# A change to a kernel

A Trainium2 kernel in Tile. Each change is traced through the code before it is run; then its result is given, and at the end why.

## The inputs

From the reference program:

~~~python
D_MODEL = 1024
BATCH = 1
SEQ = 128
DEPTH = 1
DEC_BATCH = 1
DEC_SEQ = 512
PAST_LEN = 256
GRID_W = 64
HEAD_DIM = 64
MIX_A = D_MODEL // 2
MIX_B = D_MODEL // 4
MIX_C = D_MODEL - MIX_A - MIX_B
N_HEADS_A = MIX_A // (2 * HEAD_DIM)
KEY_DIM_B = HEAD_DIM
VAL_DIM_B = HEAD_DIM
N_HEADS_B = MIX_B // VAL_DIM_B
N_HEADS_C = MIX_C // HEAD_DIM
N_KV_C = N_HEADS_C // 2
GQA_GROUP = N_HEADS_C // N_KV_C
D_FF = 4 * D_MODEL
Q_BLOCK = 128
CHUNK = 64
ROPE_THETA = 10000.0
ROPE_AXIS_PAIRS = HEAD_DIM // 4
ALPHA = (2 * DEPTH) ** 0.25
BETA = (8 * DEPTH) ** -0.25
LN_EPS = 1e-6
RMS_EPS = 1e-6
F_MIN = 1e-6
PROJ_SIZES = (MIX_A, MIX_A, MIX_A,
              N_HEADS_B * KEY_DIM_B, N_HEADS_B * KEY_DIM_B,
              N_HEADS_B * KEY_DIM_B,
              N_HEADS_B * VAL_DIM_B, N_HEADS_B * VAL_DIM_B,
              MIX_C, N_KV_C * HEAD_DIM, N_KV_C * HEAD_DIM)
N_IN = sum(PROJ_SIZES)
kernel_name = 'hybrid_diffusion_diffattn_hgrn2_gqa_step'
~~~

The reference program's inputs, by name, type and shape:

~~~text
x_prompt: float32 [1, 128, 1024]
x_sample: float32 [1, 512, 1024]
cache_a_k: float32 [1, 1, 256, 4, 2, 64]
cache_a_v: float32 [1, 1, 256, 4, 128]
cache_c_k: float32 [1, 1, 256, 2, 64]
cache_c_v: float32 [1, 1, 256, 2, 64]
state_b_fwd: float32 [1, 1, 4, 64, 64]
state_b_bwd: float32 [1, 1, 4, 64, 64]
c: float32 [1, 1024]
c_ctx: float32 [1024]
w_ada: float32 [1, 1024, 6144]
b_ada: float32 [1, 6144]
w_in: float32 [1, 1024, 3328]
w_out: float32 [1, 1024, 1024]
lam_q1: float32 [1, 64]
lam_k1: float32 [1, 64]
lam_q2: float32 [1, 64]
lam_k2: float32 [1, 64]
subln_g: float32 [1, 128]
lb_logits_fwd: float32 [1, 256]
lb_logits_bwd: float32 [1, 256]
gnorm_g: float32 [1, 64]
qnorm_g: float32 [1, 64]
knorm_g: float32 [1, 64]
ln1_g: float32 [1, 1024]
ln1_b: float32 [1, 1024]
ln2_g: float32 [1, 1024]
ln2_b: float32 [1, 1024]
w_ff1: float32 [1, 1024, 4096]
w_ff2: float32 [1, 4096, 1024]
~~~

## The kernel

This version passes the check below. Parts that the changes do not touch are left out, as marked.

~~~python
import itertools
import math
from contextlib import ExitStack
import numpy as np
import concourse.bass as bass
import concourse.tile as tile
from concourse import mybir
from concourse._compat import with_exitstack
F32 = mybir.dt.float32
F32R = mybir.dt.float32r
U8 = mybir.dt.uint8
AF = mybir.ActivationFunctionType
ALU = mybir.AluOpType
AX = mybir.AxisListType
PSUM = bass.MemoryType.PSUM
P = 128
D = 1024
NK = D // P
NTOK = 640
NT = NTOK // P
# ... lines 21 to 24 left out
HD = 64
NHA = 4
NHB = 4
DFF = 4 * D
NF = DFF // P
HALF = NTOK // 2
ALPHA = 2.0 ** 0.25
# ... lines 32 to 38 left out
CH = 64
# ... lines 40 to 44 left out
NWS = 5
NWR = 2
WPOS = (0, 1, 3, 5)
COL_QA, COL_KA, COL_VA = 0, 512, 1024
COL_QB, COL_FF, COL_FB, COL_IB = 1536, 1792, 2048, 2304
COL_C = 2816
# ... lines 51 to 53 left out
def hybrid_layer_kernel(ctx: ExitStack, tc: tile.TileContext, T):
    nc = tc.nc
    V, A, G, PE = nc.vector, nc.scalar, nc.gpsimd, nc.tensor
    A.preload_act_table_set("natural_log_exp_and_others")
    const = ctx.enter_context(tc.tile_pool(name="const", bufs=1))
    right = ctx.enter_context(ExitStack())
    wp = right.enter_context(tc.tile_pool(name="wp", bufs=NWS, side="right"))
# ... lines 61 to 63 left out
    ident = ctile("ident", [P, P])
    sel = ctile("sel", [P, 2 * P], F32R)
    grows = ctile("grows", [P, D], F32R)
    eps = ctile("eps", [P, 1])
# ... lines 68 to 72 left out
    def split(hi, lo, src):
        A.copy(hi, src)
        V.tensor_tensor(lo, src, f32(hi), op=ALU.subtract)
    def wslots(name, src, cols, kper, row0=0, nslot=None, swap=False, pool=wp):
        n = sum(w for _, w in cols)
        nslot = nslot or NK // kper
        out = []
        for s in range(nslot):
            raw = pool.tile([P, kper * n], F32, tag="wr", name=f"{name}_r{s}", bufs=NWR)
            lo = pool.tile([P, kper * n], F32R, tag="wl", name=f"{name}_l{s}", bufs=NWS)
            hi = pool.tile([P, kper * n], F32R, tag="wh", name=f"{name}_h{s}", bufs=NWS)
            lv = lo.rearrange("p (k n) -> p k n", n=n)
            rv = raw.rearrange("p (k n) -> p k n", n=n)
            off = 0
            r0 = row0 + s * kper * P
            for c0, w in cols:
                nc.sync.dma_start(
                    rv[:, :, off : off + w],
                    src[r0 : r0 + kper * P, c0 : c0 + w].rearrange("(k p) n -> p k n", p=P),
                )
                off += w
            hv = hi.rearrange("p (k n) -> p k n", n=n)
            if swap:
                for k in range(kper):
                    h_, l_ = (v[:, k, 0:256].rearrange("p (h d c) -> p d h c", d=2, h=2) for v in (hv, lv))
                    split(h_, l_, rv[:, k, 0:256].rearrange("p (d h c) -> p d h c", d=2, h=2))
                if n > 256:
                    split(hv[:, :, 256:n], lv[:, :, 256:n], rv[:, :, 256:n])
            else:
                split(hi, lo, raw)
            for k in range(kper):
                out.append((hv[:, k, :], lv[:, k, :]))
        return out
    def mm3(ps, s, m, start, stop):
        PE.matmul(ps, s[0], m[0], start=start, stop=False)
        PE.matmul(ps, s[0], m[1], start=False, stop=False)
        PE.matmul(ps, s[1], m[0], start=False, stop=stop)
# ... lines 110 to 112 left out
    def ada_rows(r, ps, parts, bias=None):
# ... lines 114 to 137 left out
    NXT, NMISC, NADA = 1, 1, 1
    pp = startps.enter_context(tc.tile_pool(name="startps", bufs=1, space=PSUM, reuse_waits="tile"))
    with ExitStack() as sctx:
        sp = sctx.enter_context(tc.tile_pool(name="startsb", bufs=1, reuse_waits="tile"))
# ... lines 142 to 164 left out
        def ada_load(j):
            parts = []
            for s in range(2):
                raw = sp.tile([P, 4, 2, P], F32, tag="adar0", name=f"adaw{j}_{s}", bufs=12)
# ... lines 169 to 187 left out
        acc = [pp.tile([P, 512], F32, tag=f"acc{i}", name=f"acc{i}") for i in range(5)]
# ... lines 189 to 199 left out
        with tc.manual_schedule(engines={mybir.EngineType.PE}):
            for j in range(NK):
# ... lines 202 to 227 left out
                pm = pp.tile([P, 512], F32, tag="misc", name=f"psm{j}", bufs=NMISC)
# ... lines 229 to 243 left out
    p1 = big.enter_context(tc.tile_pool(name="p1", bufs=1, reuse_waits="tile"))
# ... lines 245 to 255 left out
    for i, kind in enumerate("bbq"):
        dst = b_tile(i) if kind == "b" else p1t("u4", [P, NTOK], name="b_q0")
        for sl, ps in ((slice(0, 384), acc[i][:, 0:384]), (slice(384, NTOK), acc[3 + i // 2][:, i % 2 * 256 : i % 2 * 256 + 256])):
# ... lines 259 to 267 left out
    pps = big.enter_context(tc.tile_pool(name="p1ps", bufs=2, space=PSUM, reuse_waits="tile"))
# ... lines 269 to 323 left out
        A.activation(t, t, AF.Exp, scale=-1.0)
        A.activation(t, t, AF.Ln, bias=one)
        A.activation(t, t, AF.Exp, scale=-1.0)
# ... lines 327 to 338 left out
        ps = ps_mm(f"ps{name}{a}")
# ... lines 340 to 354 left out
        V.tensor_tensor(q, q, t, op=ALU.mult)
    def tok_gemm(name, c0, dst, eng):
        wk = wslots(f"w{name}", T["w_in"], ((c0, 256),), 4)
# ... lines 358 to 372 left out
    for st in sts:
# ... lines 374 to 378 left out
    def b_scores(h):
# ... lines 380 to 382 left out
        src = bq[h // 2][(h % 2) * HD : (h % 2 + 1) * HD, :]
# ... lines 384 to 388 left out
        st = sts[h % 2]
# ... lines 390 to 399 left out
        V.tensor_tensor(qhat, qhat, q, op=ALU.mult)
        khts = []
        for p0, npair in GROUPS:
# ... lines 403 to 414 left out
            pt = ps_o(f"pskht{h}{p0}")
# ... lines 416 to 420 left out
            def blocks(dst, kt, qt, w, first, rows_=slice(0, P)):
                for i in range(n // w):
                    o = i * w % P
                    tc_ = slice(i * w, (i + 1) * w)
                    c0 = i * w // P * CH + i * w % CH
# ... lines 426 to 466 left out
    def b_state(h, parts):
        hc, att, qhat, dec, st, stn, khts = parts
# ... lines 469 to 488 left out
    def b_out(h, parts):
        hc, att, qhat, dec, st, stn, khts = parts
# ... lines 491 to 493 left out
        with tc.manual_schedule(engines={mybir.EngineType.PE}):
# ... lines 495 to 503 left out
    def b_final():
# ... lines 505 to 507 left out
        g1 = gb.rearrange("p t v -> p (t v)")
# ... lines 509 to 512 left out
        A.activation(ss, ss, AF.Ln, scale=1.0 / HD, bias=eps)
        A.activation(ss, ss, AF.Exp, scale=-0.5)
# ... lines 515 to 518 left out
        V.tensor_tensor(sq, sq, g1, op=ALU.mult)
        V.tensor_tensor(o1, o1, sq, op=ALU.mult)
        for i in range(2):
            pt = ps_s(f"psbt{i}")
# ... lines 523 to 534 left out
        V.tensor_tensor(dst, dst, tmp, op=ALU.add)
# ... lines 536 to 543 left out
        g.src = (ck, cv)
# ... lines 545 to 549 left out
        for dst, src in zip((g.ck, g.cv), g.src):
# ... lines 551 to 564 left out
        for lo, n, srcs in ((0, NLAT, [z[:, g.kcol : g.kcol + P] for z in g.z[1:]]),
                            (NLAT, NPAST, [g.ck[:, 0, :], g.ck[:, 1, :]])):
# ... lines 567 to 573 left out
    def queries(g, pairs):
        if not hasattr(g, "q"):
            g.q = {}
        for j, (col, ms) in enumerate(pairs):
# ... lines 578 to 580 left out
            for hf, (tag, m) in enumerate(ms):
                qd = p1t(g.qtags[tag], [P, NLAT], F32R, name=f"q{g.name}{tag}")
                ql = p1t(g.ltags[tag], [P, NLAT], F32R, name=f"ql{g.name}{tag}")
                src = pq[hf * HD : (hf + 1) * HD, :]
# ... lines 585 to 601 left out
        ps = ps_s(f"pss{name}")
        qs = slice((t - 1) * P, t * P)
        for lo, n in ((0, 512), (512, 256)):
# ... lines 605 to 611 left out
    def transpose_p(pr, name):
        tags = ("u4", "u5", "a_vh", "a_vl") if name[0] == "C" else ("u4", "u5")
        pT = p1t(tags[next(pt_count) % len(tags)], [P, NKC, P], name=f"pT{name}")
        for s in range(2):
            pt = ps_o(f"pst{name}{s}")
            for c in range(3):
                PE.transpose(pt[:, c * P : (c + 1) * P], pr[:, (3 * s + c) * P : (3 * s + c + 1) * P], ident)
            dst = pT[:, 3 * s : 3 * s + 3, :].rearrange("p c t -> p (c t)")
            if s:
                V.tensor_copy(dst, pt[:, 0:384])
            else:
                A.copy(dst, pt[:, 0:384])
        return pT
    def av(po, g, pT, c0, n):
        for c in range(NKC):
            PE.matmul(po, pT[:, c, :], vals(g, c, c0, n), start=(c == 0), stop=(c == NKC - 1))
    pt_count = itertools.count()
    p_count = itertools.count()
    def a_gemm(h):
# ... lines 631 to 633 left out
        wk = wslots(f"wa{h}", T["w_in"], [(c + h * P, P) for c in (COL_QA, COL_KA, COL_VA)], 2)
        def tile_(t):
            ps = ps_mm(f"psA{h}{t}")
            for k in range(NK):
                mm3(ps[:, 0:384], xcols(k, t * P, P), wk[k], k == 0, k == NK - 1)
            if t == 0:
                z = z_tile(g, t)
                A.copy(z[:, 0:384], ps[:, 0:384])
                nc.gpsimd.dma_start(T["new_a_k"][:, h * P : (h + 1) * P], z[:, P : 2 * P])
                nc.gpsimd.dma_start(T["new_a_v"][:, h * P : (h + 1) * P], z[:, 2 * P : 3 * P])
            else:
                z = z_tile(g, t)
                rope(z[:, 0:256], ps[:, 0:256], z[:, 256:512], t - 1, 4)
                A.copy(z[:, 256:384], ps[:, 256:384])
            g.z.append(z)
        g.tiles = [lambda t=t: tile_(t) for t in range(NT)]
# ... lines 650 to 653 left out
    def a_norm(g, h):
        A.activation(g.ss, g.ss, AF.Ln, scale=1.0 / P, bias=epsA)
        A.activation(g.ss, g.ss, AF.Exp, scale=-0.5)
        for lo, hi in ((0, 1), (1, NT)):
            po = ps_o(f"psao{h}{lo}")
            for t in range(lo, hi):
                V.tensor_scalar(g.o[:, t, :], g.o[:, t, :], g.ss[:, t : t + 1], None, op0=ALU.mult)
                PE.transpose(po[:, (t - lo) * P : (t - lo + 1) * P], g.o[:, t, :], ident)
            A.mul(mixed[:, blk[h], lo * P : hi * P], po[:, 0 : (hi - lo) * P], subc)
    def a_ctx(g, h):
        ps = ps_s(f"pscs{h}").rearrange("p (m k) -> p m k", m=2)
        for m in range(2):
            r = slice(m * HD, (m + 1) * HD)
# ... lines 667 to 671 left out
        for m in range(2):
            A.activation(pr[:, m * P : (m + 1) * P], ps[:, m, 0:P], AF.Exp, bias=nm[:, m : m + 1],
                         accum_out=sm[:, m : m + 1])
        V.reciprocal(sm, sm)
        V.tensor_tensor(sm, sm, cvec, op=ALU.mult)
        V.tensor_scalar(pr[:, P : 2 * P], pr[:, P : 2 * P], sm[:, 1:2], None, op0=ALU.mult)
        V.scalar_tensor_tensor(pr[:, 0:P], pr[:, 0:P], sm[:, 0:1], pr[:, P : 2 * P], op0=ALU.mult, op1=ALU.add)
        pt = ps_o(f"psct{h}")
        PE.transpose(pt[:, 0:P], pr[:, 0:P], ident)
        A.copy(pr[:, 2 * P : 3 * P], pt[:, 0:P])
# ... lines 682 to 685 left out
    def a_prep(g, h):
        queries(g, [(0, ((2 * (h % 2), 0), (2 * (h % 2) + 1, 1)))])
        keys(g)
        g.o = p1t(("ao", "ao2")[h % 2], [P, NT, P], name=f"ao{h}")
        g.ss = p1t("ass", [P, NT], bufs=2, name=f"ass{h}")
        g.rs = {}
    def a_unit(g, h, t):
        nm = f"A{h}{t}"
        def s1():
# ... lines 695 to 699 left out
            V.scalar_tensor_tensor(pr[0], pr[1], rs[:, 2:3], pr[0], op0=ALU.mult, op1=ALU.add)
            g.rs[t] = rs
            return pr[0]
        def s3(pT):
# ... lines 704 to 707 left out
            if t == NT - 1:
                a_norm(g, h)
        return s1, s3, nm
    def pipeline(units, pre, post):
        prs, pts = {}, {}
        for n in range(len(units) + 2):
            for f in pre.get(n, ()):
                f()
            if n < len(units):
                prs[n] = units[n][0]()
            m = n - 1
            if 0 <= m < len(units):
                pts[m] = transpose_p(prs.pop(m), units[m][2])
            m = n - 2
            if 0 <= m < len(units):
                units[m][1](pts.pop(m))
            for f in post.get(n, ()):
                f()
    def c_gemm():
# ... lines 727 to 729 left out
        wk = wslots("wc", T["w_in"], ((COL_C, 512),), 2)
        def tile_(t):
            ps = ps_mm(f"psC{t}")
            for k in range(NK):
                mm3(ps, xcols(k, t * P, P), wk[k], k == 0, k == NK - 1)
# ... lines 735 to 737 left out
            V.tensor_reduce(ss, sq.rearrange("p (g v) -> p g v", v=HD), axis=AX.X, op=ALU.add)
            A.activation(ss, ss, AF.Ln, scale=1.0 / HD, bias=eps)
            A.activation(ss, ss, AF.Exp, scale=-0.5)
# ... lines 741 to 749 left out
            for lo, n, gg in ((0, 4, qng), (256, 2, kng)):
                zz = zn[:, lo : lo + n * HD].rearrange("p (g v) -> p g v", v=HD)
                V.tensor_tensor(zz, zz, gg.rearrange("p (o v) -> p o v", o=1).to_broadcast([P, n, HD]), op=ALU.mult)
            if t == 0:
                A.copy(z[:, 384:512], ps[:, 384:512])
                nc.gpsimd.dma_start(T["new_c_k"], z[:, 256:384])
                nc.gpsimd.dma_start(T["new_c_v"], z[:, 384:512])
            else:
                rt = p1t("tmp", [P, GMAX], bufs=3, name=f"rt{t}")
                rope(z[:, 0:384], zn, rt, t - 1, 6)
                A.copy(z[:, 384:512], ps[:, 384:512])
            g.z.append(z)
        g.tiles = [lambda t=t: tile_(t) for t in range(NT)]
        return g
    def c_ctx(g):
        ps = ps_s("psccs").rearrange("p (n k) -> p n k", n=2)
        for j in range(4):
            n = j // 2
            r = slice(n * HD, (n + 1) * HD)
# ... lines 769 to 773 left out
        for j in range(4):
            A.activation(pr[:, j * P : (j + 1) * P], ps[:, j // 2, (j % 2) * P : (j % 2 + 1) * P], AF.Exp, bias=nm[:, j : j + 1],
# ... lines 776 to 779 left out
        pt = ps_o("pscct")
        for j in range(4):
            PE.transpose(pt[:, j * P : (j + 1) * P], pr[:, j * P : (j + 1) * P], ident)
        A.copy(pr, pt)
        po = ps_o("pscco")
        for j in range(4):
            v0 = g.vcol + (j // 2) * HD
            r = slice(j % 2 * HD, (j % 2 + 1) * HD)
            PE.matmul(po[r, j // 2 * P : (j // 2 + 1) * P], g.z[0][:, v0 : v0 + HD], pr[:, j * P : (j + 1) * P],
                      start=True, stop=True)
        A.copy(mixed[:, 6:8, 0:P], po[:, 0:256].rearrange("p (i n) -> p i n", i=2))
    def c_ctx_qk(g):
# ... lines 792 to 794 left out
        for i, c in enumerate((0, P, 256)):
            PE.transpose(pc[:, i * P : (i + 1) * P], g.z[0][:, c : c + P], ident)
        A.copy(g.cqk[:, 2, :], pc[:, 256:384])
        A.mul(g.cqk[0:HD, 0, :], pc[0:HD, 0:P], QSCALE)
        A.mul(g.cqk[0:HD, 1, :], pc[HD:P, 0:P], QSCALE)
        A.mul(cq[HD:P, 0, :], pc[0:HD, P : 2 * P], QSCALE)
        A.mul(cq[HD:P, 1, :], pc[HD:P, P : 2 * P], QSCALE)
# ... lines 802 to 805 left out
    def c_unit(g, t, j):
        nm = f"C{t}{j}"
        def s1():
# ... lines 809 to 813 left out
        def s3(pT):
# ... lines 815 to 820 left out
            for c in range(NKC):
                v = vals(g, c, n * HD, HD)
                for r, w in ((slice(0, HD), g.pT), (slice(HD, P), pT)):
                    PE.matmul(g.po[r, n * P : (n + 1) * P], v, w[:, c, :], start=(c == 0), stop=(c == NKC - 1))
            if j == 3:
                A.copy(mixed[:, 6:8, t * P : (t + 1) * P], g.po[:, 0:256].rearrange("p (i n) -> p i n", i=2))
        return s1, s3, nm
    brow = const.tile([P, 2 * P], F32, tag="brow", name="brow")
    G.memset(brow, 0.0)
    def ada_part(c0, ps, r, bias=None):
        parts = []
        for s, tag in enumerate(("wh", "wl")):
            raw = wp.tile([P, 4, 256], F32, tag=tag, name=f"wad{c0}_{s}", bufs=NWS)
            nc.sync.dma_start(raw, T["w_ada"][s * 512 : (s + 1) * 512, c0 : c0 + 256].rearrange("(k p) n -> p k n", p=P))
            parts += [raw[:, k, :] for k in range(4)]
        ada_rows(r, ps, parts, bias)
    def ada_cols(c0, dst, k0, bias, r):
        pm = ps_mm(f"psada{c0}")
        ada_part(c0, pm, r)
        pm = pm[:, 256:260]
        for i in range(2):
            PE.matmul(pm[:, 2 * i : 2 * i + 2], r[:, i * P : (i + 1) * P], selc, start=True, stop=True)
        for i in range(2):
            V.tensor_scalar(dst[:, k0 + i, :], pm[:, 2 * i : 2 * i + 2], colc[:, bias + k0 + i : bias + k0 + i + 1], None, op0=ALU.add)
    def gate_part(c0, getps, r, i, parts=None, ps=None):
        for p in (0, 16):
            nc.gpsimd.dma_start(brow[p : p + 2, :], T["b_ada"][:, c0 : c0 + 256].to_broadcast([2, 256]))
        if parts is None:
            ada_part(c0, getps(f"psadag{c0}"), r, brow)
        else:
            ada_rows(r, ps, parts, brow)
        g = grows[:, i * 256 : (i + 1) * 256]
        A.copy(g, r)
        V.scalar_tensor_tensor(g, f32(g), lows, r, op0=ALU.mult, op1=ALU.add)
    gr, parts, tok, wks = {}, {}, {}, {}
    def scores(h):
        parts[h] = b_scores(h)
    def load(name):
        if name == "q1":
            wks[name] = wslots("wq1", T["w_in"], ((COL_QB + P, P),), 8)
        elif name == "fb2":
            wks[name] = wslots("wfb2", T["w_in"], ((COL_FF + P, P), (COL_FB + P, P)), 4, swap=True)
        elif name == "ib":
            tok[name] = tok_gemm("ib", COL_IB, ib, A.copy)
        elif name == "gb":
            tok[name] = tok_gemm("gb", COL_IB + 256, gb, A.copy)
        else:
            gr[0] = a_gemm(0)
    def start(h):
        gr[h] = a_gemm(h) if h < NHA else c_gemm()
    def tiles(h, *ts):
        for t in ts:
# ... lines 873 to 886 left out
    def ada(i, tag):
        r = p1t(tag, [P, 2 * P], name=f"ada{i}")
        if i < 8:
            c, dst, bias = ((3, sh2, 21), (4, sc2, 29))[i // 4]
            ada_cols(c * D + i % 4 * 256, dst, i % 4 * 2, bias, r)
        else:
            gate_part(2 * D + i % 4 * 256, ps_mm, r, i % 4)
    gates(0)
    load("ib")
# ... lines 896 to 899 left out
    load("fb2")
# ... lines 901 to 907 left out
    load("q1")
    b_state(0, parts[0])
    gates(2)
    scores(1)
    load("gb")
# ... lines 913 to 916 left out
    b_out(0, parts[0])
    tok["gb"](4)
    b_state(1, parts[1])
# ... lines 920 to 923 left out
    b_out(1, parts[1])
# ... lines 925 to 928 left out
    load("a0")
# ... lines 930 to 934 left out
    b_state(2, parts[2])
# ... lines 936 to 939 left out
    b_state(3, parts[3])
    lam_()
    gr[0].tiles[4]()
    b_out(2, parts[2])
    prep(0)
    prep_ctx(0)
    nu = NT - 1
    units = [None] * (NHA * nu + 4 * nu)
    pre, post = {}, {}
    for h in range(NHA):
        for t in range(1, NT):
            n = h * nu + t - 1
            pre.setdefault(n, []).append(lambda n=n, h=h, t=t: units.__setitem__(n, a_unit(gr[h], h, t)))
    def put(n, *fs):
        post.setdefault(n, []).extend(fs)
    put(0, lambda: b_out(3, parts[3]))
# ... lines 956 to 973 left out
    put(8, lambda: start(3))
    put(8, lambda: tiles(3, 0))
    put(8, lambda: tiles(3, 1))
    put(9, lambda: tiles(3, 2))
    put(9, lambda: tiles(3, 3))
    put(10, lambda: tiles(3, 4))
    put(10, lambda: prep(3))
    put(10, lambda: prep_ctx(3))
    put(13, lambda: start(4))
    put(13, lambda: tiles(4, 0))
    put(13, lambda: tiles(4, 1))
    put(13, lambda: tiles(4, 2))
    put(13, lambda: tiles(4, 3))
    put(13, lambda: tiles(4, 4))
    put(14, lambda: prep(4))
    put(16, lambda: queries(gr[NHA], [(P, ((2, 1), (3, 1)))]))
    put(18, lambda: prep_ctx(4))
    put(19, lambda: ada(11, "b_k0"))
    put(20, lambda: ada(8, "b_k0"))
    for t in range(1, NT):
        for j in range(4):
            n = NHA * nu + (t - 1) * 4 + j
            pre.setdefault(n, []).append(lambda n=n, t=t, j=j: units.__setitem__(n, c_unit(gr[NHA], t, j)))
    pipeline(units, pre, post)
    a2 = ctile("a2", [P, NK, 2])
    b2 = ctile("b2", [P, NK, 2])
    for v in range(2):
        V.tensor_tensor(a2[:, :, v], sc2[:, :, v], colc[:, 0:8], op=ALU.mult)
        V.tensor_tensor(b2[:, :, v], sc2[:, :, v], colc[:, 8:16], op=ALU.mult)
# ... lines 1003 to 1012 stand in the diff
            split(mparts[lo][0][:, k], mparts[lo][1][:, k], mixed[:, blk[k], lo : lo + n])
    def mcols(k, t):
        h, l = mparts[0 if t < 3 else 384]
        c = t % 3 * P
        return (h[:, k, c : c + P], l[:, k, c : c + P])
    big.close()
    xnp = ctx.enter_context(tc.tile_pool(name="xnp", bufs=1, reuse_waits="tile"))
    xn = xnp.tile([P, NT, D], F32, tag="xn", name="xn")
# ... lines 1021 to 1027 stand in the diff
    psums = ctx.enter_context(ExitStack())
    fps = [psums.enter_context(tc.tile_pool(name="outps", bufs=8, space=PSUM, reuse_waits="tile"))]
# ... lines 1030 to 1049 stand in the diff
        return out
    def small(tag, shape, name, bufs=2):
        return rowp.tile(shape, F32, tag=tag, name=name, bufs=bufs)
    def residual(t, n, ps, grow, alpha):
        sl = slice(n * 512, (n + 1) * 512)
        g = grow[1 if t == 0 else 0]
        tmp = small("t2k", [P, 512], f"rt{alpha}{t}{n}", 3)
        V.tensor_tensor(tmp, ps, g, op=ALU.mult)
        if alpha is None:
            V.tensor_tensor(xn[:, t, sl], xn[:, t, sl], tmp, op=ALU.add)
        else:
            V.scalar_tensor_tensor(xn[:, t, sl], xn[:, t, sl], alpha, tmp, op0=ALU.mult, op1=ALU.add)
    stats = {}
    def half_stats(t, n, tagn):
        if n == 0:
            stats[t] = rowp.tile([P, 2, 6], F32, tag=f"bs{t}", name=f"bs{tagn}{t}")
        V.bn_stats(stats[t][:, n, :], xn[:, t, n * 512 : (n + 1) * 512])
    def mean_rstd(t, tagn):
        mv = small("mv", [P, 3], f"mv{tagn}{t}")
        V.bn_aggr(mv[:, 0:2], stats[t])
        A.activation(mv[:, 1:2], mv[:, 1:2], AF.Ln, bias=eps)
# ... lines 1071 to 1131 stand in the diff
            r = get(f"{nm}{q}")
# ... lines 1133 to 1296 stand in the diff
    l1 = [[hp.tile([P, NTOK], F32, tag=f"hid{NF - 8 + 2 * i + q}", name=f"{nm}{q}")[:, 0:512] for q in range(2)]
          for i, nm in enumerate(("ln1_g", "ln1_b"))]
    def alpha_rows():
        for i, nm in enumerate(("ln1_g", "ln1_b")):
            for q in range(2):
                nc.gpsimd.dma_start(l1[i][q], T[nm][:, q * 512 : (q + 1) * 512].to_broadcast([P, 512]))
                A.mul(l1[i][q], l1[i][q], ALPHA)
        for t in range(NT):
            for q in range(2):
                sl = slice(q * 512, (q + 1) * 512)
                V.tensor_tensor(xn[:, t, sl], xn[:, t, sl], l1[0][q], op=ALU.mult)
                V.tensor_tensor(xn[:, t, sl], xn[:, t, sl], l1[1][q], op=ALU.add)
        for i in range(NF - 8, NF - 4):
# ... lines 1310 to 1319 stand in the diff
                nc.sync.dma_start(raw, T["w_ff2"][i * P : (i + 2) * P, n * 512 : (n + 1) * 512].rearrange("(k p) n -> p k n", p=P))
                wk = [ep.tile([P, 2, 512], F32R, tag=f"w{p}{w % NWS}", name=f"wg{n}_{i}{p}") for p in "hl"]
                split(*wk, raw)
            if n == 0 and i in parked:
                nc.sync.dma_start(hid[i], parked[i])
            g = next(gs)
            hh, hl = (ep.tile([P, NTOK], F32R, tag=f"g{p}{g % 8}", name=f"g{p}{n}{i}") for p in "hl")
            split(hh, hl, hid[i])
            if n == 0 and m == 9:
                alpha_rows()
            wall.append([p[:, i % 2] for p in wk])
            hall.append((hh, hl))
            if m < last:
# ... lines 1333 to 1339 stand in the diff
        for t in range(NT):
            ts_ = slice(t * P, (t + 1) * P)
            for m in range(last, NF):
                mm3(acc[t], (hall[m][0][:, ts_], hall[m][1][:, ts_]), wall[m], False, m == NF - 1)
            residual(t, n, acc[t], g2r, None)
            half_stats(t, n, "b")
            if n == 1:
                nmu, rstd = mean_rstd(t, "b")
                for q in range(2):
                    sl = slice(q * 512, (q + 1) * 512)
                    V.scalar_tensor_tensor(xn[:, t, sl], xn[:, t, sl], nmu, l2[0][q], op0=ALU.add, op1=ALU.mult)
                for q in range(2):
                    sl = slice(q * 512, (q + 1) * 512)
                    V.scalar_tensor_tensor(xn[:, t, sl], xn[:, t, sl], rstd, l2[1][q], op0=ALU.mult, op1=ALU.add)
                    dst = T["y_prompt"] if t == 0 else T["y_sample"][(t - 1) * P : t * P, :]
                    nc.sync.dma_start(dst[:, sl], xn[:, t, sl])
_SHAPES = {
    "x_prompt": (128, 1024), "x_sample": (512, 1024),
    "cache_a_k": (256, 512), "cache_a_v": (256, 512), "cache_c_k": (256, 128), "cache_c_v": (256, 128),
    "state_b_fwd": (4, 64, 64), "state_b_bwd": (4, 64, 64), "c": (8, 128), "c_ctx": (8, 128),
    "w_ada": (1024, 6144), "b_ada": (1, 6144), "w_in": (1024, 3328), "w_out": (1024, 1024),
    "lam_q1": (1, 64), "lam_k1": (1, 64), "lam_q2": (1, 64), "lam_k2": (1, 64), "subln_g": (1, 128),
    "lb_logits_fwd": (4, 64), "lb_logits_bwd": (4, 64), "gnorm_g": (1, 64), "qnorm_g": (1, 64),
    "knorm_g": (1, 64), "ln1_g": (1, 1024), "ln1_b": (1, 1024), "ln2_g": (1, 1024), "ln2_b": (1, 1024),
    "w_ff1": (1024, 4096), "w_ff2": (4096, 1024),
}
_OUTS = [
    ("y_prompt", (128, 1024), (1, 128, 1024)), ("y_sample", (512, 1024), (1, 512, 1024)),
    ("new_a_k", (128, 512), (1, 1, 128, 4, 2, 64)), ("new_a_v", (128, 512), (1, 1, 128, 4, 128)),
    ("new_c_k", (128, 128), (1, 1, 128, 2, 64)), ("new_c_v", (128, 128), (1, 1, 128, 2, 64)),
    ("new_state_fwd", (4, 64, 64), (1, 1, 4, 64, 64)), ("new_state_bwd", (4, 64, 64), (1, 1, 4, 64, 64)),
]
def _constants():
# ... lines 1373 to 1387 left out
    scanm = np.ones((P, NTOK), f)
# ... lines 1389 to 1391 left out
def kernel(**inputs):
# ... lines 1393 to 1396 left out
    def add(name, a):
# ... lines 1398 to 1400 left out
    for name, shape in _SHAPES.items():
        add(name, np.asarray(inputs[name]).reshape(shape))
    add("b_ada8", np.asarray(inputs["b_ada"]).reshape(48, 128))
    add("ln1_g8", np.asarray(inputs["ln1_g"]).reshape(8, 128))
    add("ln1_b8", np.asarray(inputs["ln1_b"]).reshape(8, 128))
    for name, a in _constants().items():
        add(name, a)
    for name, shape, _ in _OUTS:
# ... lines 1409 to 1412 left out
    return tuple(r.results[0][f"out_{name}"].reshape(full) for name, _, full in _OUTS)
~~~

## The check

Each version is built for the chip and then run in the instruction-level simulator with its race detector on. The run must end, and the outputs must be finite and agree with the reference within bounds. A version can fail by a data race, a semaphore race, a deadlock, NaN or inf, wrong values, a read of memory that it has not written, or a refusal by the build. The simulator fills memory that was never written with NaN and refuses most reads of bytes that still belong to an earlier tile. Tile gives a tile its slot at its first write; tiles of one tag take their slots in the order in which the code first writes them, while other ready work may be reordered; a deadlock over slots is found when the kernel is built. The race detector takes semaphore waits and drains, with what follows from them, as order. Queue order serves between TensorE's matmuls and transposes, except in the row-tile case below; on another engine it does not order a compute instruction's write after an earlier compute instruction's read, whatever the distance. It also counts as data races, when nothing orders them, two engines on one PSUM bank and 32-partition quadrant, reads included; two matmuls from different row tiles of one tiling mode into one bank and quadrant; and two Pool instructions in which different Q7 cores both read or both write the same 16 partitions, the cores being counted from each operand's start partition. A wait on an engine's compute instruction covers its earlier compute instructions. Most reads of SBUF or PSUM bytes last written under another tensor's name are refused, padding included.

## Change 1, to the kernel above

~~~diff
--- before.py
+++ after.py
@@ -1003,10 +1003,14 @@
     V.tensor_tensor(b2, b2, sh2, op=ALU.add)
     right.close()
     out = ExitStack()
-    wop = out.enter_context(tc.tile_pool(name="wop", bufs=NWS, side="right", reuse_waits="tile"))
-    mparts = {}
+    wop = out.enter_context(tc.tile_pool(name="wop", bufs=1, side="right", reuse_waits="tile"))
+    wo_raw = wop.tile([P, 2, 1024], F32, tag="wr", name="wo_raw")
+    for i in (3, 0, 1, 2, 4):
+        wop.tile([P, 2, 1024], F32R, tag=f"w{i}", name=f"wo_{i}")
+    mparts, mpool = {}, {}
     for i, (lo, n) in enumerate(((384, 256), (0, 384))):
         mp = out.enter_context(tc.tile_pool(name=f"mxp{i}", bufs=1, side="right", reuse_waits="tile"))
+        mpool[lo] = mp
         mparts[lo] = [mp.tile([P, NK, n], F32R, tag=f"mx{p}", name=f"mx{p}{lo}") for p in "hl"]
     for lo, n in ((0, 384), (384, 256)):
         for k in range(NK):
@@ -1021,7 +1025,7 @@
     for t in range(NT):
         nc.gpsimd.dma_start(xn[:, t, :], T["x_prompt"] if t == 0 else T["x_sample"][(t - 1) * P : t * P, :])
     rowp = ctx.enter_context(tc.tile_pool(name="rowp", bufs=1, reuse_waits="tile"))
-    stp = ctx.enter_context(tc.tile_pool(name="stp", bufs=2, reuse_waits="tile"))
+    stp = ctx.enter_context(tc.tile_pool(name="stp", bufs=1, reuse_waits="tile"))
     dram = ctx.enter_context(tc.tile_pool(name="hdram", bufs=1, space=bass.MemoryType.DRAM))
     stens = ctx.enter_context(ExitStack())
     sps = stens.enter_context(tc.tile_pool(name="stens", bufs=1, reuse_waits="tile"))
@@ -1030,20 +1034,17 @@
     def ps_f(name):
         return fps[0].tile([P, 512], F32, tag="f", name=name)
     sums = {}
-    def parts(pool, *names):
+    def parts(*names):
         for n in names:
-            sums[n] = [pool.tile([P, 4, HALF], F32R, tag=f"{n}{p}", name=f"{n}{p}") for p in "hl"]
-    parts(sps, "a11", "a12", "s2", "s1", "a22")
-    rawp = ExitStack()
-    raws = rawp.enter_context(tc.tile_pool(name="quads", bufs=1, reuse_waits="tile"))
-    raws = {(i, j): raws.tile([P, 4, HALF], F32, tag=f"q{i}{j}", name=f"q{i}{j}") for i in range(2) for j in range(2)}
-    def st_tile(name):
-        return stp.tile([P, 2, NTOK], F32, tag="st", name=name)
-    def gate_rows(name, n):
+            t = sps.tile([P, 2, 4, HALF], F32R, tag=n, name=n)
+            sums[n] = [t[:, 0], t[:, 1]]
+    rawp = stens.enter_context(tc.tile_pool(name="quads", bufs=1, reuse_waits="tile"))
+    raws = {(i, j): rawp.tile([P, 4, HALF], F32, tag=f"q{i}{j}", name=f"q{i}{j}") for j in range(2) for i in range(2)}
+    def gate_rows(name, n, pss=None):
         out = []
         for v in range(2):
             row = rowp.tile([P, 512], F32, tag=f"row{v}", name=f"{name}{n}{v}")
-            pm = ps_f(f"psab{name}{n}{v}")
+            pm = pss[v] if pss else ps_f(f"psab{name}{n}{v}")
             PE.matmul(pm, sel[:, v * P : (v + 1) * P], grows[:, n * 512 : (n + 1) * 512], start=True, stop=True)
             A.copy(row, pm)
             out.append(row)
@@ -1071,61 +1072,140 @@
         A.activation(mv[:, 1:2], mv[:, 1:2], AF.Exp, scale=-0.5)
         V.tensor_scalar(mv[:, 2:3], mv[:, 0:1], -1.0, None, op0=ALU.mult)
         return mv[:, 2:3], mv[:, 1:2]
-    def normalize(t):
-        nmu, rstd = mean_rstd(t, "a")
-        V.tensor_tensor(nmu, nmu, rstd, op=ALU.mult)
-        A.activation(xn[:, t, :], xn[:, t, :], AF.Identity, scale=rstd, bias=nmu)
-    def to_h2(t):
-        v = 1 if t == 0 else 0
-        parts = ((0, 64, 0, 256), (64, 64, 1, 0)) if t == 2 else ((0, P, t // 3, t * P - t // 3 * HALF),)
+    def norm_stats(t):
+        mv = small("mv", [P, 3], f"mva{t}")
+        V.bn_aggr(mv[:, 0:2], stats[t])
+        V.tensor_scalar(mv[:, 2:3], mv[:, 0:1], -1.0, None, op0=ALU.mult)
+        return mv
+    def normalize(t, mv):
+        A.activation(mv[:, 1:2], mv[:, 1:2], AF.Ln, bias=eps)
+        A.activation(mv[:, 1:2], mv[:, 1:2], AF.Exp, scale=-0.5)
+        A.mul(mv[:, 2:3], mv[:, 2:3], mv[:, 1:2])
+        A.activation(xn[:, t, :], xn[:, t, :], AF.Identity, scale=mv[:, 1:2], bias=mv[:, 2:3])
+    pst = {}
+    def turn(t):
         for q in range(2):
-            pt = ps_f(f"psh{t}{q}")
+            pst[t, q] = ps_f(f"psh{t}{q}")
             for k in range(4):
                 kk = q * 4 + k
-                PE.transpose(pt[:, k * P : (k + 1) * P], xn[:, t, kk * P : (kk + 1) * P], ident)
+                PE.transpose(pst[t, q][:, k * P : (k + 1) * P], xn[:, t, kk * P : (kk + 1) * P], ident)
+    def h2(t, q):
+        v = 1 if t == 0 else 0
+        spans = ((0, 64, 0, 256), (64, 64, 1, 0)) if t == 2 else ((0, P, t // 3, t * P - t // 3 * HALF),)
+        for o, n, th, c0 in spans:
             for k in range(4):
                 kk = q * 4 + k
-                for o, n, th, c0 in parts:
-                    A.activation(raws[th, q][:, k, c0 : c0 + n], pt[:, k * P + o : k * P + o + n], AF.Identity,
-                                 scale=a2[:, kk, v : v + 1], bias=b2[:, kk, v : v + 1])
-    def split_sum(n, src, cols=slice(0, HALF)):
-        split(sums[n][0][:, :, cols], sums[n][1][:, :, cols], src[:, :, cols])
-    def first_sums(s1, s2, *span):
-        c = slice(*span)
-        V.tensor_tensor(s1[:, :, c], raws[1, 0][:, :, c], raws[1, 1][:, :, c], op=ALU.add)
-        V.tensor_tensor(s2[:, :, c], s1[:, :, c], raws[0, 0][:, :, c], op=ALU.subtract)
-        split_sum("s2", s2, c)
-        split_sum("s1", s1, c)
-        split_sum("a22", raws[1, 1], c)
-    def last_sums(s2):
-        s3 = st_tile("s3r").rearrange("p a b -> p (a b)").rearrange("p (k n) -> p k n", n=HALF)
-        V.tensor_tensor(s3, raws[0, 0], raws[1, 0], op=ALU.subtract)
-        V.tensor_tensor(s2, raws[0, 1], s2, op=ALU.subtract)
-        rawp.close()
-        parts(stens.enter_context(tc.tile_pool(name="stens2", bufs=1, reuse_waits="tile")), "s3", "s4")
-        split_sum("s3", s3)
-        split_sum("s4", s2)
-    for n in range(2):
-        g1r = gate_rows("g1", n)
-        wk = wslots(f"wo{n}", T["w_out"], ((n * 512, 512),), 2, pool=wop)
-        for t in range(NT):
-            ps = ps_f(f"pswo{n}{t}")
-            for k in range(NK):
-                mm3(ps, mcols(k, t), wk[k], k == 0, k == NK - 1)
-            residual(t, n, ps, g1r, ALPHA)
-            half_stats(t, n, "a")
-            if n == 1:
-                normalize(t)
-                if 0 < t < 4:
-                    to_h2(t - 1)
-                if t == 3:
-                    split_sum("a11", raws[0, 0])
-                    split_sum("a12", raws[0, 1])
+                dst, src = raws[th, q][:, k, c0 : c0 + n], pst[t, q][:, k * P + o : k * P + o + n]
+                if q:
+                    V.tensor_scalar(dst, src, a2[:, kk, v : v + 1], b2[:, kk, v : v + 1], op0=ALU.mult, op1=ALU.add)
+                else:
+                    A.activation(dst, src, AF.Identity, scale=a2[:, kk, v : v + 1], bias=b2[:, kk, v : v + 1])
+    def split_sum(n, src, lo=0, hi=HALF):
+        split(sums[n][0][:, :, lo:hi], sums[n][1][:, :, lo:hi], src[:, :, lo:hi])
+    NU = NF // 2
+    U = {}
+    class Unit:
+        pass
+    def load(u, pool, tag):
+        g = U[u] = Unit()
+        g.w = {}
+        g.r = pool.tile([P, 2, 4, 2, P], F32, tag=tag, name=f"wf_r{u}")
+        for i in range(2):
+            nc.sync.dma_start(
+                g.r[:, i].rearrange("p k c n -> p k (c n)"),
+                T["w_ff1"][i * 512 : (i + 1) * 512, u * 256 : (u + 1) * 256].rearrange("(k p) n -> p k n", p=P),
+            )
+    def b_sums(u, pool, tag):
+        g = U[u]
+        r = g.r
+        g.t = t = pool.tile([P, 4, 4, P], F32, tag=tag, name=f"wf_t{u}")
+        V.tensor_tensor(t[:, 0:2], r[:, :, :, 1, :], r[:, 0].rearrange("p k c n -> p c k n"), op=ALU.subtract)
+        V.tensor_tensor(t[:, 2], r[:, 1, :, 1, :], t[:, 0], op=ALU.subtract)
+        V.tensor_tensor(t[:, 3], r[:, 1, :, 0, :], t[:, 2], op=ALU.subtract)
+    f12, f3 = [None] * 2, [None] * 2
+    def take(u, what, lo=None, hi=None):
+        g, o = U[u], u % 2
+        names, off, src = {
+            1: (("b11",), 0, lambda: g.r[:, 0:1, :, 0, :]),
+            2: (("b21", "b22"), 2, lambda: g.r[:, 1].rearrange("p k c n -> p c k n")),
+            3: (("t1", "t3", "t2", "t4"), 0, lambda: g.t),
+        }[what]
+        lo, hi = lo or 0, hi or len(names)
+        if what == 3:
+            h, l = f3[o][0][:, lo:hi], f3[o][1][:, lo:hi]
+        else:
+            n = len(names)
+            h, l = f12[o][:, off + lo : off + hi], f12[o][:, off + n + lo : off + n + hi]
+        split(h, l, src()[:, lo:hi])
+        for i in range(lo, hi):
+            g.w[names[i]] = (h[:, i - lo], l[:, i - lo])
+    def wo_weights(n):
+        out = []
+        for s in range(4):
+            i = n * 4 + s
+            w = wop.tile([P, 2, 1024], F32R, tag=f"w{i % NWS}", name=f"wo{n}_{s}")
+            raw = wo_raw[:, i % 2]
+            nc.sync.dma_start(raw.rearrange("p (k n) -> p k n", n=512),
+                              T["w_out"][s * 256 : (s + 1) * 256, n * 512 : (n + 1) * 512].rearrange("(k p) n -> p k n", p=P))
+            split(w[:, 0], w[:, 1], raw)
+            out += [(w[:, 0, k * 512 : (k + 1) * 512], w[:, 1, k * 512 : (k + 1) * 512]) for k in range(2)]
+        return out
+    def wo_gemm(t, n, wk):
+        ps = ps_f(f"pswo{n}{t}")
+        for k in range(NK):
+            mm3(ps, mcols(k, t), wk[k], k == 0, k == NK - 1)
+        return ps
+    g1r = gate_rows("g1", 0)
+    wk = wo_weights(0)
+    for t in range(NT):
+        ps = wo_gemm(t, 0, wk)
+        residual(t, 0, ps, g1r, ALPHA)
+        half_stats(t, 0, "a")
+        if t == 0:
+            load(0, sps, "s1")
+            load(1, sps, "a22")
+        if t == 2:
+            b_sums(0, sps, "s2")
+        if t == 3:
+            b_sums(1, stp, "st")
+    region = ctx.enter_context(ExitStack())
+    region.enter_context(tc.manual_schedule(engines={mybir.EngineType.PE, mybir.EngineType.Activation, mybir.EngineType.DVE}))
+    wk = wo_weights(1)
+    parts("a11", "a12")
+    mvs = {}
+    for t in range(NT):
+        ps = wo_gemm(t, 1, wk)
+        if t == 0:
+            g1r = gate_rows("g1", 1)
+        if 0 < t < 4:
+            turn(t - 1)
+        residual(t, 1, ps, g1r, ALPHA)
+        half_stats(t, 1, "a")
+        mvs[t] = norm_stats(t)
+        if t == 4:
+            break
+        if t > 0:
+            h2(t - 1, 0)
+            h2(t - 1, 1)
+        normalize(t, mvs[t])
+        if t == 1:
+            f3[0] = [wop.tile([P, 4, 4, P], F32R, tag=tag, name=f"wf3{p}0") for p, tag in (("h", "wr"), ("l", "w3"))]
+            take(0, 3)
+        if t == 2:
+            f12 = [mpool[0].tile([P, 6, 4, P], F32R, tag=f"mx{p}", name=f"wf12{p}") for p in "hl"]
+            split_sum("a11", raws[0, 0], 0, 256)
+            split_sum("a12", raws[0, 1], 0, 256)
+        if t == 3:
+            split_sum("a12", raws[0, 1], 256)
+            split_sum("a11", raws[0, 0], 256)
+            take(0, 1)
+            take(0, 2, 0, 1)
     psums.close()
-    out.close()
     fps[0] = psums.enter_context(tc.tile_pool(name="ffps", bufs=2, space=PSUM, reuse_waits="tile"))
-    mid = ExitStack()
-    fw = mid.enter_context(tc.tile_pool(name="fw", bufs=1, side="right", reuse_waits="tile"))
+    for b in "xyzf":
+        fps[0].tile([P, 512], F32, tag=b, name=f"ps_{b}")
+    f3[1] = [mpool[384].tile([P, 4, 4, P], F32R, tag=f"mx{p}", name=f"wf3{p}1") for p in "hl"]
+    kept = wop.tile([P, 6, HALF], F32, tag="w4", name="kept")
     def l_rows(nm, get):
         out = []
         for q in range(2):
@@ -1133,164 +1213,209 @@
             nc.gpsimd.dma_start(r, T[nm][:, q * 512 : (q + 1) * 512].to_broadcast([P, 512]))
             out.append(r)
         return out
-    for tag, n in (("fr0", 16), ("f1h0", 4), ("f1l0", 4), ("f1h1", 4), ("f1l1", 4), ("f2h0", 8), ("f2l0", 8),
-                   ("f3h0", 16), ("f3l0", 16), ("fr1", 16), ("ft", 16), ("f2h1", 8), ("f2l1", 8), ("f3h1", 16), ("f3l1", 16), ("pad", 6)):
-        fw.tile([P, n * P], F32, tag=tag, name=f"{tag}_")
-    NU = NF // 2
     hid = {}
-    def weights(u):
-        o = u % 2
-        r = fw.tile([P, 2, 4, 2, P], F32, tag=f"fr{o}", name=f"wf_r{u}")
-        for i in range(2):
-            nc.sync.dma_start(
-                r[:, i].rearrange("p k c n -> p k (c n)"),
-                T["w_ff1"][i * 512 : (i + 1) * 512, u * 256 : (u + 1) * 256].rearrange("(k p) n -> p k n", p=P),
-            )
-        w = {}
-        def take(tag, names, src):
-            hi, lo = (fw.tile([P, len(names), 4, P], F32R, tag=f"{tag}{p}{o}", name=f"w{tag}{p}{u}") for p in "hl")
-            split(hi, lo, src)
-            w.update((n, (hi[:, i], lo[:, i])) for i, n in enumerate(names))
-        def rows_():
-            take("f1", ("b11",), r[:, 0:1, :, 0, :])
-            take("f2", ("b21", "b22"), r[:, 1].rearrange("p k c n -> p c k n"))
-        def sums_():
-            t = fw.tile([P, 4, 4, P], F32, tag="ft", name=f"wf_t{u}")
-            V.tensor_tensor(t[:, 0:2], r[:, :, :, 1, :], r[:, 0].rearrange("p k c n -> p c k n"), op=ALU.subtract)
-            V.tensor_tensor(t[:, 2], r[:, 1, :, 1, :], t[:, 0], op=ALU.subtract)
-            V.tensor_tensor(t[:, 3], r[:, 1, :, 0, :], t[:, 2], op=ALU.subtract)
-            take("f3", ("t1", "t3", "t2", "t4"), t)
-        return w, rows_, sums_
-    class Unit:
-        pass
-    units = {}
-    def unit(u, w):
-        g = Unit()
-        g.w = w
-        g.ps = {b: fps[0].tile([P, 512], F32, tag=b, name=f"ps{b}{u}") for b in "xyz"}
-        return g
+    def banks(u):
+        U[u].ps = {b: fps[0].tile([P, 512], F32, tag=b, name=f"ps{b}{u}") for b in "xyz"}
     def prod(u, b, sn, wn, start):
-        g = units[u]
-        ps = g.ps[b][:, 0:HALF]
+        ps = U[u].ps[b][:, 0:HALF]
         sh, sl = sums[sn]
-        wh, wl = g.w[wn]
+        wh, wl = U[u].w[wn]
         for k in range(4):
             for i, (a_, b_) in enumerate(((wh, sh), (wh, sl), (wl, sh))):
                 PE.matmul(ps, a_[:, k, :], b_[:, k, :], start=start and k == 0 and i == 0, stop=k == 3 and i == 2,
                           skip_group_check=True)
     def keep(u, i):
-        t = fw.tile([P, HALF], F32, tag="fs", name=f"hs{u}{i}", bufs=4)
-        A.copy(t, units[u].ps["x"][:, 0:HALF])
-        return t
+        t = kept[:, (3 * u + i - 1) % 6, :]
+        A.copy(t, U[u].ps["x"][:, 0:HALF])
+        setattr(U[u], f"s{i}", t)
     def relu2(v, src, on_act):
         if on_act:
             A.activation(v, src, AF.Relu)
             A.activation(v, v, AF.Square)
         else:
             V.scalar_tensor_tensor(v, src, 0.0, src, op0=ALU.max, op1=ALU.mult)
-    def out_sum(u, b, kept, j, th, on_act):
-        g = units[u]
-        v = g.h[:, j, th * HALF : (th + 1) * HALF]
-        V.tensor_tensor(v, g.ps[b][:, 0:HALF], kept, op=ALU.add)
+    def out_sum(u, b, s, j, th, on_act):
+        g = U[u]
+        v = st[:, u % 2, j, th * HALF : (th + 1) * HALF]
+        V.tensor_tensor(v, g.ps[b][:, 0:HALF], s, op=ALU.add)
         relu2(v, v, on_act)
     def m1(u):
         prod(u, "x", "a11", "b11", True)
-        units[u].s1 = keep(u, 1)
+        keep(u, 1)
     def m2(u):
         prod(u, "y", "a12", "b21", True)
-    def first_out(u):
-        units[u].h = st_tile(f"hid{u}")
-        out_sum(u, "y", units[u].s1, 0, 0, False)
     def m6(u):
         prod(u, "x", "s2", "t2", False)
-        units[u].s2 = keep(u, 2)
     def m5(u):
         prod(u, "z", "s1", "t1", True)
     def m7(u):
         prod(u, "x", "s3", "t3", False)
-        out_sum(u, "z", keep(u, 3), 1, 1, False)
+        keep(u, 3)
     def m4(u):
         prod(u, "x", "a22", "t4", False)
-        relu2(units[u].h[:, 0, HALF:NTOK], units[u].ps["x"][:, 0:HALF], True)
-        store(u, 0)
     def m3(u):
         prod(u, "z", "s4", "b22", False)
-        out_sum(u, "z", units[u].s2, 1, 0, True)
+    def c11(u):
+        out_sum(u, "y", U[u].s1, 0, 0, False)
+    def c22(u):
+        out_sum(u, "z", U[u].s3, 1, 1, False)
+    def c21(u):
+        relu2(st[:, u % 2, 0, HALF:NTOK], U[u].ps["x"][:, 0:HALF], True)
+        store(u, 0)
+    def c12(u):
+        out_sum(u, "z", U[u].s2, 1, 0, True)
         store(u, 1)
     parked = {}
     def store(u, j):
         i = 2 * u + j
-        t = units[u].h[:, j, :]
+        t = st[:, u % 2, j, :]
         if i < NF - 4:
             parked[i] = dram.tile([P, NTOK], F32, tag=f"hd{i}", name=f"hd{i}")
             nc.gpsimd.dma_start(parked[i], t)
         else:
             hid[i] = t
-    def gate2(i):
-        r = fw.tile([P, 2, 4, 2, P], F32, tag=f"fr{i % 2}", name=f"wad2{i}").rearrange("p i k c n -> p i k (c n)")
+    def gate2(i, tag):
+        r = wop.tile([P, 2, 4, 256], F32, tag=tag, name=f"wad2{i}")
         c0 = 5 * D + i * 256
         for h in range(2):
             nc.sync.dma_start(r[:, h], T["w_ada"][h * 512 : (h + 1) * 512, c0 : c0 + 256].rearrange("(k p) n -> p k n", p=P))
-        gate_part(c0, None, small("t2k", [P, 512], f"adar2{i}", 3)[:, 0:256], i, [r[:, h, k] for h in range(2) for k in range(4)],
-                  fps[0].tile([P, 512], F32, tag="f", name=f"psadag2{i}"))
-    s1r, s2r = (st_tile(n).rearrange("p a b -> p (a b)").rearrange("p (k n) -> p k n", n=HALF) for n in ("s1r", "s2r"))
-    with tc.manual_schedule(engines={mybir.EngineType.PE}):
-        w0, rows0, sums0 = weights(0)
-        w1, rows1, sums1 = weights(1)
-        rows0()
-        to_h2(3)
-        units[0], units[1] = unit(0, w0), unit(1, w1)
-        m1(0)
-        rows1()
-        first_sums(s1r, s2r, 0, 192)
-        m1(1)
-        m2(0)
-        to_h2(4)
-        first_sums(s1r, s2r, 192, HALF)
-        sums0()
-        m2(1)
-        last_sums(s2r)
-        first_out(0)
-        m6(0)
-        m5(0)
-        sums1()
-        m7(0)
-        first_out(1)
-        m6(1)
-        m4(0)
-        m3(0)
-        m5(1)
-        m7(1)
-        for u in range(2, NU):
-            w, rows_, sums_ = weights(u)
-            units[u] = unit(u, w)
-            rows_()
-            sums_()
-            m1(u)
+        return lambda: gate_part(c0, None, small("t2k", [P, 512], f"adar2{i}", 3)[:, 0:256], i,
+                                 [r[:, h, k] for h in range(2) for k in range(4)],
+                                 fps[0].tile([P, 512], F32, tag="f", name=f"psadag2{i}"))
+    s1r, s2r, s3r = (wop.tile([P, 4, HALF], F32, tag=f"w{i}", name=f"s{i + 1}r") for i in range(3))
+    def sums12(lo, hi):
+        c = slice(lo, hi)
+        V.tensor_tensor(s1r[:, :, c], raws[1, 0][:, :, c], raws[1, 1][:, :, c], op=ALU.add)
+        V.tensor_tensor(s2r[:, :, c], s1r[:, :, c], raws[0, 0][:, :, c], op=ALU.subtract)
+    banks(0)
+    banks(1)
+    m1(0)
+    turn(3)
+    m2(0)
+    h2(3, 0)
+    take(1, 1)
+    h2(3, 1)
+    normalize(4, mvs[4])
+    m1(1)
+    turn(4)
+    take(1, 2, 0, 1)
+    sums12(0, 192)
+    m2(1)
+    take(1, 3, 2, 3)
+    h2(4, 0)
+    h2(4, 1)
+    parts("s2")
+    split_sum("s2", s2r, 0, 192)
+    sums12(192, HALF)
+    split_sum("s2", s2r, 192)
+    m6(0)
+    keep(0, 2)
+    parts("s1")
+    split_sum("s1", s1r)
+    m6(1)
+    keep(1, 2)
+    load(2, wop, "w0")
+    m5(0)
+    V.tensor_tensor(s3r, raws[0, 0], raws[1, 0], op=ALU.subtract)
+    sums["s3"] = [rawp.tile([P, 4, HALF], F32R, tag=f"q{i}0", name=f"s3{i}") for i in range(2)]
+    take(1, 3, 0, 2)
+    split_sum("s3", s3r)
+    m5(1)
+    take(1, 2, 1, 2)
+    take(1, 3, 3, 4)
+    m7(0)
+    take(0, 2, 1, 2)
+    parts("a22")
+    split_sum("a22", raws[1, 1])
+    m7(1)
+    V.tensor_tensor(s2r, raws[0, 1], s2r, op=ALU.subtract)
+    sums["s4"] = [rawp.tile([P, 4, HALF], F32R, tag=f"q{i}1", name=f"s4{i}") for i in range(2)]
+    st = stp.tile([P, 2, 2, NTOK], F32, tag="st", name="st")
+    c11(0)
+    m4(0)
+    split_sum("s4", s2r)
+    load(3, wop, "w1")
+    c21(0)
+    c22(0)
+    m3(0)
+    take(2, 1)
+    c11(1)
+    c22(1)
+    m4(1)
+    c21(1)
+    c12(0)
+    m3(1)
+    take(2, 2)
+    b_sums(2, wop, "w2")
+    c12(1)
+    take(2, 3)
+    pair0 = {}
+    def first_pair():
+        f = f12[0].rearrange("p a k n -> p a (k n)")
+        gh, gl = (f3[0][i].rearrange("p a k n -> p (a k n)")[:, 0 : 2 * NTOK].rearrange("p (i n) -> p i n", n=NTOK) for i in range(2))
+        pair0.update(w=[f[:, 0:2], f[:, 2:4]], g=[gh, gl])
+    for u in range(2, NU):
+        more = u + 1 < NU
+        gate = None
+        banks(u)
+        if u + 2 < NU:
+            load(u + 2, wop, f"w{u % 2}")
+        elif more:
+            raw0 = wop.tile([P, 2, 512], F32, tag=f"w{u % 2}", name="wg0_0r")
+            nc.sync.dma_start(raw0, T["w_ff2"][(NF - 4) * P : (NF - 2) * P, 0:512].rearrange("(k p) n -> p k n", p=P))
+        m1(u)
+        if u > 2:
+            c22(u - 1)
+        if more:
+            b_sums(u + 1, wop, "w2")
+            take(u + 1, 1)
+        if u > 2:
             m4(u - 1)
+            c21(u - 1)
             m3(u - 1)
-            m2(u)
-            first_out(u)
-            m6(u)
-            m5(u)
-            m7(u)
+            c12(u - 1)
+        if more:
+            take(u + 1, 2)
+        else:
+            first_pair()
+            split(*pair0["w"], raw0)
+        m2(u)
+        c11(u)
+        if more:
+            take(u + 1, 3)
             if 8 <= u < 12:
-                gate2(u - 8)
-        m4(NU - 1)
-        m3(NU - 1)
-    psums.close()
-    mid.close()
+                gate = gate2(u - 8, f"w{(u + 1) % 2}")
+        else:
+            split(*pair0["g"], st[:, 0])
+        m6(u)
+        keep(u, 2)
+        m5(u)
+        m7(u)
+        if gate:
+            gate()
+    acc = [fps[0].tile([P, 512], F32, tag=b, name=f"psy0{t}") for t, b in enumerate("ffxyz")]
+    wall = [[p[:, i] for p in pair0["w"]] for i in range(2)]
+    hall = [[p[:, i] for p in pair0["g"]] for i in range(2)]
+    def first_rows(*ts):
+        for t in ts:
+            for m in range(2):
+                mm3(acc[t], [p[:, t * P : (t + 1) * P] for p in hall[m]], wall[m], m == 0, False)
+    c22(NU - 1)
+    first_rows(0)
+    m4(NU - 1)
+    c21(NU - 1)
+    first_rows(1)
+    m3(NU - 1)
+    c12(NU - 1)
+    first_rows(2, 3, 4)
+    region.close()
+    out.close()
     stens.close()
-    fps[0] = ctx.enter_context(tc.tile_pool(name="endps", bufs=8, space=PSUM, reuse_waits="tile"))
     hp = ctx.enter_context(tc.tile_pool(name="hidp", bufs=1, reuse_waits="tile"))
     ep = ctx.enter_context(tc.tile_pool(name="ep", bufs=1, side="right", reuse_waits="tile"))
-    for o in range(NWR):
-        ep.tile([P, 2, 512], F32, tag=f"wr{o}", name=f"wr_{o}")
-    for o in range(8):
-        for tag, n in ((f"wh{o}", 1024), (f"wl{o}", 1024), (f"gh{2 * o}", NTOK), (f"gl{2 * o}", NTOK),
-                       (f"gh{2 * o + 1}", NTOK), (f"gl{2 * o + 1}", NTOK)):
-            if o < (NWS if tag[0] == "w" else 4):
-                ep.tile([P, n], F32R, tag=tag, name=f"{tag}_")
+    for tag in ("wr0", "wr1", "gh5", "gl5", "gh6", "gl6", "gh0", "gl0", "gh1", "gl1", "wh0", "wl0", "gh2", "gl2", "gh3", "gl3",
+                "wh1", "wl1", "gh4", "gl4", "wh2", "wl2", "gh7", "gl7", "wh3", "wl3", "wh4", "wl4"):
+        ep.tile([P, NTOK] if tag[0] == "g" else [P, 2, 512], F32 if tag[1] == "r" else F32R, tag=tag, name=f"{tag}_")
     order = [NF - 4, NF - 3] + list(range(NF - 4)) + [NF - 2, NF - 1]
     for i in range(NF - 8):
         hid[i] = hp.tile([P, NTOK], F32, tag=f"hid{i}", name=f"hidb{i}")
@@ -1310,10 +1435,15 @@
             hid[i] = hp.tile([P, NTOK], F32, tag=f"hid{i}", name=f"hidb{i}")
     ws, gs = itertools.count(), itertools.count()
     for n in range(2):
-        acc = [ps_f(f"psy{n}{t}") for t in range(NT)]
         last = NF - 8
-        wall, hall = [], []
+        if n:
+            psums.close()
+            fps[0] = ctx.enter_context(tc.tile_pool(name="endps", bufs=8, space=PSUM, reuse_waits="tile"))
+            acc = [ps_f(f"psy{n}{t}") for t in range(NT)]
+            wall, hall = [], []
         for m, i in enumerate(order):
+            if n == 0 and m < 2:
+                continue
             if i % 2 == 0:
                 w = next(ws)
                 raw = ep.tile([P, 2, 512], F32, tag=f"wr{w % NWR}", name=f"wg{n}_{i}r")
@@ -1333,7 +1463,7 @@
                 for t in range(NT):
                     ts_ = slice(t * P, (t + 1) * P)
                     mm3(acc[t], (hh[:, ts_], hl[:, ts_]), wall[m], m == 0, False)
-        g2r = gate_rows("g2", n)
+        g2r = gate_rows("g2", n, [fps[0].tile([P, 512], F32, tag=b, name=f"psabg2{b}") for b in "xy"] if n == 0 else None)
         if n == 1:
             l2 = [l_rows(nm, lambda name, i=i: hp.tile([P, NTOK], F32, tag=f"hid{2 * i + int(name[-1])}", name=name)[:, 0:512])
                   for i, nm in enumerate(("ln2_g", "ln2_b"))]
~~~

### Trace

1. Inventory, in diff order.
- `wop` goes to bufs=1: tags "wr" and w0..w4, 8 KiB each. `mpool` keeps the two `mxp` pools.
- `stp` goes to bufs=1. `parts` now makes one [P, 2, 4, 320] tile per name in `sps`, with tag = the name. `quads` moves into `stens`. `gate_rows` may take given PSUM tiles.
- `normalize`, `turn`, `h2`, `split_sum`, `load`, `b_sums` and `take` are rewritten; weights use borrowed tags (s1, a22, s2, st, wr, w3, mxh/mxl).
- `region` fixes the order of PE, Activation and DVE from the second pass on.
- `psums` is reopened as `ffps`. `kept` takes w4, and s1r/s2r/s3r take w0..w2.
- The unit sequence is unrolled for units 0 and 1, then looped for 2..15. The first two w_ff2 rows move before the pools close.
- The end phase skips m < 2 at n = 0 and opens `endps` only at n = 1.

2. w_out weights. `i = n * 4 + s` and `w{i % NWS}` give w0..w3 for n = 0 and w4, w0, w1, w2 for n = 1. `wo_weights(1)` is emitted after all five n = 0 products, so its tiles need only readers that come earlier on PE. `wo_raw[:, i % 2]` is refilled by DMA after the split that read that half, an ordinary dependency within one tile. This closes.

3. Borrowed right-side slots. f3[0] takes "wr" and "w3" at t = 1 of the second pass: the last reader of `wo_raw` is the split of i = 7 and that of w3 is wo_gemm(4, 0), both earlier. A [P, 4, 4, 128] tile is 2048 × 4 = 8192 B, equal to the slot. f12 takes mxh/mxl of mpool[0], 3072 elements against 8 × 384 = 3072. `kept` is 6 × 320 × 4 = 7680 B in w4, whose last reader is also wo_gemm(4, 1). All close.

4. PSUM in `ffps`: tags x, y, z, f with two buffers each make eight banks. turn(3) takes both f banks; turn(4) needs them back, and `h2(3, 0)` and `h2(3, 1)` are written before turn(4). `banks(2)` needs the x, y, z banks of unit 0, whose last readers c21(0), c22(0), c12(0) and c11(0) all precede the loop. Product m6 has start False on x after m1 opened it with start True and `keep(u, 1)` read it, so x carries m1 + m6 as intended. This closes.

5. Borrowed `sps` slots, bufs=1. The writers are `load(0, sps, "s1")`, `load(1, sps, "a22")`, `b_sums(0, sps, "s2")` and `b_sums(1, stp, "st")`. Does every read of the borrowed tile precede the first write of the named sum?
- s2 holds U[0].t. Its only read is `take(0, 3)` at t = 1, well before `parts("s2")`.
- st holds U[1].t. Its reads are take(1, 3, 2, 3), take(1, 3, 0, 2) and take(1, 3, 3, 4), the last before `st = stp.tile(...)` and c11(0).
- a22 holds U[1].r. Its reads are b_sums(1), take(1, 1), take(1, 2, 0, 1) and take(1, 2, 1, 2). `parts("a22")` comes after the last.
- s1 holds U[0].r. Its reads are b_sums(0), take(0, 1), take(0, 2, 0, 1) and `take(0, 2, 1, 2)`. The next step follows that one.

6. What does `take(0, 2, 1, 2)` read? `g = U[0]`, names ("b21", "b22"), and src is `g.r[:, 1].rearrange("p k c n -> p c k n")` cut to [:, 1:2]. It is therefore the c = 1 half of the lower rows of U[0].r, the DMA-loaded tile in slot "s1". Nothing replaces `U[0].r` after load(0).
The written sequence is:
`keep(0, 2)`
`parts("s1")`
`split_sum("s1", s1r)`
m6(1), keep(1, 2), load(2), m5(0), the s3 work, m5(1), take(1, 2, 1, 2), take(1, 3, 3, 4), m7(0)
`take(0, 2, 1, 2)`
The s1 sum tile gets its slot at `A.copy(hi, src)` in `split_sum("s1", s1r)`. With one buffer, that write needs U[0].r released, and release waits for every accessor, the later take included. That take's `A.copy` is on Activation, behind the s1 copy.

7. Can the scheduler put the take first? Both copies lie inside `tc.manual_schedule(engines={... PE, Activation, DVE})`, entered through `region` before the second pass and closed only by `region.close()` after `first_rows(2, 3, 4)`. Activation keeps the written order. The s1 copy waits for the take, and the take stands behind the s1 copy on the same engine. The cycle depends on no timing.
Could "s1" have a second slot? `sps` is `tc.tile_pool(name="stens", bufs=1, reuse_waits="tile")`, and neither `load` nor `parts` passes bufs. Could the two tiles differ in tag? `load` uses `tag=tag` = "s1", and `parts` uses `tag=n` = "s1". The cycle stands.

8. Remaining places, briefly. sums["s3"] takes q00 and q10 after the s3r subtraction, the last reader of raws[0, 0] and raws[1, 0]. sums["s4"] takes q01 and q11 after split a22 and the s2r update, which close raws[1, 1] and raws[0, 1]. load(2) on w0 follows split_sum("s1", s1r); load(3) on w1 follows split_sum("s4", s2r).
Middle trip, u = 8: gate2(0, "w1") displaces U[9].r, last read by take(9, 2), while take(9, 3) reads g.t. `gate()` then reads the tile before load(11) reuses w1. Last trip, u = 15: `first_pair` reuses f12[0] and f3[0], last used by the even unit 14, whose m3 precedes those splits on PE. These close.

9. New operands: `h2` at q = 1 uses a VectorE tensor_scalar with one PSUM input and two fp32 [P, 1] scalars, which is legal. `A.mul(mv[:, 2:3], mv[:, 2:3], mv[:, 1:2])` is a per-partition scale on ScalarE, also legal.

10. Weighing. The one fault found is the slot cycle on tag "s1": `split_sum("s1", s1r)` needs the slot that `take(0, 2, 1, 2)` still reads later in the fixed Activation order. It is certain on every schedule and met while the kernel is built, before any simulated read. If the builder did hand over the slot early, the late take would read another tile's bytes, a less likely form of the same fault. The forecast is a deadlock over slots.

Verdict before the run: it deadlocks (chance of passing: 4 in 100).

### Result

The version deadlocked.

~~~text
DeadlockException: Deadlock detected!
Tile wf_r2_5749 (needed by I-5750, InstDMACopy from kernel.py::1114) is waiting for a slot of tag 'w0' of pool 'wop' (bufs=1); all of that tag's slots are held by s1r_5606.
Tile wf_r3_5838 (needed by I-5839, InstDMACopy from kernel.py::1114) is waiting for a slot of tag 'w1' of pool 'wop' (bufs=1); all of that tag's slots are held by s2r_5607.
Tile s1_5733 (needed by I-5734, InstTensorCopy from kernel.py::74) is waiting for a slot of tag 's1' (without tag= or offset=, a tile's tag is its name) of pool 'stens' (bufs=1); all of that tag's slots are held by wf_r0_5177.
If the tiles on a line above must be live at the same time, raise bufs= for their tag or give some of them another tag.
  line 1540, in kernel: with tile.TileContext(nc) as tc:
~~~

## Trying a fix

Steps 5 to 7 found this: s1_5733 is the sum tile and wf_r0_5177 is U[0].r, held for the late take. The waits for s1r_5606 (w0) and s2r_5607 (w1) stand behind that blocked Activation copy. The take has to move ahead of it.

~~~diff
--- before.py
+++ after.py
@@ -1311,4 +1311,5 @@
     m6(0)
     keep(0, 2)
+    take(0, 2, 1, 2)
     parts("s1")
     split_sum("s1", s1r)
@@ -1325,5 +1326,4 @@
     take(1, 3, 3, 4)
     m7(0)
-    take(0, 2, 1, 2)
     parts("a22")
     split_sum("a22", raws[1, 1])
~~~

With the take first, every reader of U[0].r precedes the s1 copy on Activation and VectorE. Its outputs are planes 3 and 5 of f12[0], which no other unit 0 weight uses and which stay untouched until take(2, 2), after m3(0). The w0 and w1 waits then clear. No space is added. The remaining risk is a later race or slot fault that the deadlock hid; the recounted loop shows none. Chance of passing: 85 in 100.

The patched version passed the check.

The pass confirms that moving the late take is enough to open the cycle, and that the deadlock hid no fault the check can see; the patched version was not run on a chip. The patch cures the fault. It gives up the take's later place: `split_sum("s1", s1r)`, and through it `m5(0)`, now stands behind the take's copy and subtraction. Writing `take(0, 2)` whole at t = 3 would serve too, untested. Nor did the take have to move ahead: a slot for `U[0].r` that the sum does not share would also open the cycle if SBUF has room for it.

## Why change 1 failed

The rule of the first write comes from the check's description; that the earlier tile still held the slot is in the message. Before the change the sum's two parts had the tags "s1h" and "s1l" to themselves: `w_ff1` loads took "fr0" and "fr1" of the pool `fw`, and the fixed order covered PE alone.

On a chip. The build stops while the instructions are being ordered, so no program exists and nothing reaches a chip.

The trace in hindsight. Steps 5, 6 and 7 decided it, and what they say of the "s1" slot holds. Step 5's "only read" of `U[0].t` is inexact: `b_sums` itself reads `t[:, 0]` and `t[:, 2]`, and the same goes for its list for `U[1].t`; those reads come earlier and change nothing. The message settles step 10's doubt that the builder might hand the slot over early. The waits on w0 and w1 are consequences, which the trace did not list as waits. The failing version never got past the build; the pass of the patched version is what supports the places that steps 3, 4 and 8 closed. No second fault showed.

To carry over. When a change parks a tile in a slot that a later tile has to take, and the order of some engines is fixed, list every access to the parked tile and check that none stands in that order behind the later tile's first write, or behind work that waits for that write.
